# A change to a kernel

A Trainium2 kernel in raw Bass. Each change is traced through the code before it is run; then its result is given, and at the end why.

## The inputs

From the reference program:

~~~python
D_MODEL = 1024
BATCH = 1
SEQ = 512
DEPTH = 1
DEC_BATCH = 1
DEC_SEQ = 32
PAST_LEN = 128
CHUNK = 64
N_HEADS = D_MODEL // 128
HEAD_DIM = 64
V_DIM = 2 * HEAD_DIM
QK_WIDTH = N_HEADS * 2 * HEAD_DIM
V_WIDTH = N_HEADS * V_DIM
ROT_DIM = HEAD_DIM // 4
ROPE_THETA = 500000.0
ATTN_SCALE = HEAD_DIM ** -0.5
Q_BLOCK = 128
POOL_WINDOWS = (2, 4, 8, 16)
N_POOL_GROUPS = 4
POOL_WIDTH = D_MODEL // 2
POOL_GROUP_DIM = POOL_WIDTH // N_POOL_GROUPS
POOL_BUF = max(POOL_WINDOWS) - 1
N_EXPERT_GROUPS = 4
EXPERTS_PER_GROUP = 4
N_EXPERTS = N_EXPERT_GROUPS * EXPERTS_PER_GROUP
EXPERT_TOP_K = 2
EXPERT_HIDDEN = D_MODEL // 2
IN_WIDTH = POOL_WIDTH + 2 * QK_WIDTH + V_WIDTH + 2 * D_MODEL
IN_SPLITS = (POOL_WIDTH, POOL_WIDTH + QK_WIDTH, POOL_WIDTH + 2 * QK_WIDTH, POOL_WIDTH + 2 * QK_WIDTH + V_WIDTH)
RMS_EPS = 1e-6
kernel_name = 'hybrid_pool_diffattn_hiermoe_stream_step'
~~~

The reference program's inputs, by name, type and shape:

~~~text
x_prompt: float32 [1, 512, 1024]
x_sample: float32 [1, 32, 1024]
cache_k: float32 [1, 1, 128, 8, 128]
cache_v: float32 [1, 1, 128, 8, 128]
state_pool: float32 [1, 1, 15, 512]
norm_mix_g: float32 [1, 1024]
w_in: float32 [1, 1024, 5632]
b_gate: float32 [1, 2048]
lambda_q1: float32 [1, 64]
lambda_k1: float32 [1, 64]
lambda_q2: float32 [1, 64]
lambda_k2: float32 [1, 64]
subln_g: float32 [1, 128]
pool_w: float32 [1, 4, 128, 128]
pool_scale: float32 [1, 512]
w_pool_branch: float32 [1, 512, 1024]
w_attn_branch: float32 [1, 1024, 1024]
w_out: float32 [1, 1024, 1024]
norm_ffn_g: float32 [1, 1024]
w_router_group: float32 [1, 1024, 4]
b_router_group: float32 [1, 4]
w_router_expert: float32 [1, 4, 1024, 4]
b_router_expert: float32 [1, 4, 4]
w_expert_gate: float32 [1, 16, 1024, 512]
w_expert_up: float32 [1, 16, 1024, 512]
w_expert_down: float32 [1, 16, 512, 1024]
final_norm_g: float32 [1024]
~~~

## The kernel

This version passes the check below. Parts that the changes do not touch are left out, as marked.

~~~python
import math
from contextlib import ExitStack
import concourse.bass as bass
import numpy as np
from concourse import mybir
F32 = mybir.dt.float32
F32R = mybir.dt.float32r
I32 = mybir.dt.int32
ALU = mybir.AluOpType
ACT = mybir.ActivationFunctionType
AX = mybir.AxisListType
P = 128
D = 1024
KD = D // P
SEQ, DEC, PAST = 512, 32, 128
TOK = SEQ + DEC
HALF = TOK // 2
NT = 5
# ... lines 19 to 27 left out
EXPERTS, EG, EPG, HID = 16, 4, 4, 512
Q0, GATE0 = POOLW, POOLW + 3 * D
NEG = -1e30
CLAMP, SQ_SCALE, MAP_SCALE = 2.0 ** 100, 2.0 ** -40, 2.0 ** -9
TILES_PER_EXPERT = -(-TOK // P)
# ... lines 33 to 39 stand in the diff
RA, S, RM = 4, 4, 24
C_ID, C_COS, C_SIN, C_INV, C_TRI, C_ONE = 0, 128, 288, 448, 508, 636
C_IOTA, C_VAL, C_LIST, C_STEP, C_TILE, C_NONE, C_SLOT, C_W = (
    764, 780, 785, 795, 799, 805, 806, 934)
def constants():
# ... lines 45 to 57 left out
    c[:, C_IOTA:C_IOTA + EXPERTS] = np.arange(EXPERTS) - 99
    valid = np.ones((P, NT))
    valid[:LAST, 4] = 0
    c[:, C_VAL:C_VAL + NT] = valid[:, ORDER]
    tok = np.arange(NT * P).reshape(NT, P).T.astype(np.float32)
# ... lines 63 to 72 stand in the diff
    base0 = nc.sbuf_base
    base0 = (base0 + 63) // 64 * 64
    K = 1024
# ... lines 76 to 88 left out
    with ExitStack() as ctx:
        sem = lambda n: ctx.enter_context(nc.semaphore(n))
# ... lines 91 to 93 left out
        small = region(52 * K)
        cst = small("cst", [P, C_W])
# ... lines 96 to 104 left out
        rsx = small("rsx", [P, NT])
        mx = small("mx", [P, 2, 2])
        nb = small("nb", [P, 2, 2])
        esum = small("esum", [P, 2, 2])
        rinv = small("rinv", [P, 2, 2])
        rsa = small("rsa", [P, NT, HEADS])
        ssb = small("ssb", [P, NT, HEADS])
        shift = small("shift", [P, 2])
# ... lines 113 to 119 stand in the diff
        ydn = at("ydn", 98 * K + 128, [P, 2], I32)
        wgh = at("wgh", 98 * K, [P, NT, 2], F32R)
        wgl = at("wgl", 98 * K + 64, [P, NT, 2])
        over = small("over", [P, 1], I32)
        ids = small("ids", [P, 1], I32)
# ... lines 125 to 164 left out
        xg = r3("xg", [P, 2, D])
        xh = r3("xh", [P, KD, P], F32R)
        xl = r3("xl", [P, KD, P], F32R)
# ... lines 168 to 172 left out
        item_w = at("item_w", r3.pos[0], [P, 2, 2, NT, TILE_COLS * EXPERTS], F32R)
# ... lines 174 to 187 left out
        rawM = at("rawM", 99 * K, [P, RM, SLOT])
        r5 = region(195 * K)
        h2T = r5("h2T", [P, KD, P])
# ... lines 191 to 201 stand in the diff
        woh = [at(f"woh{i}", o * K, [P, 2, SLOT], F32R) for i, o in enumerate((99, 119))]
        wol = [at(f"wol{i}", o * K, [P, 2, SLOT], F32R) for i, o in enumerate((107, 127))]
        hb = at("hb", 187 * K, [P, 2, D])
# ... lines 205 to 209 left out
        gb = at("gb", 203 * K, [P, D])
# ... lines 211 to 217 left out
        ps = ctx.enter_context(nc.psum_tensor("ps", [P, 8, 512], F32))
        h2d = nc.dram_tensor("h2_rows", [TOK, D], F32, kind="Internal").ap()
        acc_rows = nc.dram_tensor("sum_rows", [TOK, D], F32, kind="Internal").ap()
        id_in, cst_in, w_small, x_in = sem("id_in"), sem("cst_in"), sem("w_small"), [sem(f"x_in{t}") for t in range(NT)]
        raw_in = [sem(f"raw_in{i}") for i in range(RA)]
        raw_h = [sem(f"raw_head{i}") for i in range(RA)]
        hi_done, lo_done, mm_done = sem("hi_done"), sem("lo_done"), sem("mm_done")
        dch, ach = sem("dve_chain"), sem("act_chain")
        ms_done, rt_done, xn_done, xt_mm, xt_hi, xt_lo = (sem(n) for n in (
            "ms_done", "root_done", "xn_done", "xt_mm", "xt_hi", "xt_lo"))
        st_in, st_mm, st_ev, pad_done = sem("state_in"), sem("state_mm"), sem("state_ev"), sem("pad_done")
        last_mm, ws_act, ws_dve, pool_done, dh_done, dl_done = (sem(n) for n in (
            "last_mm", "ws_act", "ws_dve", "pool_done", "pool_hi", "pool_lo"))
        out_done, lam_s, lam_e, lam_done = sem("out_done"), sem("lam_sums"), sem("lam_exp"), sem("lam_done")
        acc_mm, acc_ev, rope_done, vhi_done, vlo_done, ckv_in, kv_out = (sem(n) for n in (
            "acc_mm", "acc_ev", "rope_done", "vhi_done", "vlo_done", "ckv_in", "kv_out"))
        tr_mm, tr_hi, tr_lo, sc_mm, nb_done, exp_done, am_done, ta_mm, ath_done, atl_done, av_mm, av_ev = (
            sem(n) for n in ("tr_mm", "tr_hi", "tr_lo", "sc_mm", "nb_done", "exp_done", "am_done", "ta_mm",
                             "ath_done", "atl_done", "av_mm", "av_ev"))
        sq_done, cl_done, an_done, at_mm, at_hi, at_lo = sem("sq_done"), sem("clamp_done"), sem("an_done"), sem("at_mm"), sem("at_hi"), sem("at_lo")
        ab_sum, ab_hi, ab_lo, o_mm, o_ev = (sem(n) for n in (
            "ab_sum", "ab_hi", "ab_lo", "o_mm", "o_ev"))
        gb_in, h2_done, h2_mm, h2_ev, lg_mm, gd_done, ge_done, sel_done, pos_mm, hot_done, ls_mm, id_done, xg_clear = (
            sem(n) for n in ("gain_in", "h2_done", "h2_mm", "h2_ev", "lg_mm", "gd_done", "ge_done",
                             "sel_done", "pos_mm", "hot_done", "list_mm", "id_done", "xg_clear"))
        eps_done, warm_chain, dec_done = sem("eps_done"), sem("warm_chain"), sem("dec_done")
        cum_done, gb_mm, gb_ev, gate_done = sem("cum_done"), sem("gate_mm"), sem("gate_ev"), sem("gate_done")
        sp_go = sem("sp_go")
        m_raw = [sem(f"m_raw{i}") for i in range(RM)]
        m_hi, m_lo, m_mm, p_go, xg_mm, xg_hi, xg_lo = (sem(n) for n in (
            "m_hi", "m_lo", "m_mm", "pool_go", "xg_mm", "xg_hi", "xg_lo"))
        si_done, hid_done, hid_mm, hid_hi, hid_lo, y_ev = (sem(n) for n in (
            "silu_done", "hid_done", "hid_mm", "hid_hi", "hid_lo", "y_ev"))
        g_in = [sem(f"gather_in{i}") for i in range(2)]
        y_out = [sem(f"y_out{i}") for i in range(2)]
# ... lines 253 to 259 stand in the diff
        acc_in, wgt_done, lw_mm, lw_done = sem("acc_in"), sem("wgt_done"), sem("lw_mm"), sem("lw_done")
        y15_sum, rs15, y15_done = sem("last_sum"), sem("last_scale"), sem("last_done")
        g_ch, s_ch = sem("gather_copy"), sem("scatter_copy")
        id_m = cst[:, C_ID:C_ID + P]
        col = lambda t: slice(P * t, P * t + P) if t < 4 else slice(TOK - P, TOK)
        w_in = a["w_in"][0]
        def columns(w, c0, rows0, rows=4):
# ... lines 267 to 331 left out
        def _(sp):
# ... lines 333 to 340 left out
            sp.dma_start(x[0:LAST, 4, :], xp[SEQ - LAST:SEQ]).then_inc(x_in[4], 16)
# ... lines 342 to 344 left out
            sp.dma_start(cst[:, P:C_W], a["cst"][:, P:C_W]).then_inc(cst_in, 16)
# ... lines 346 to 364 left out
            def load_head(n, h, q):
                sp.wait_ge(lo_done, n - RA + 1)
                sp.sem_inc(sp_go, 1)
# ... lines 368 to 376 left out
            def head_loads(h):
                g = h - 1
                for q in range(4):
# ... lines 380 to 384 left out
                    if q == 0:
# ... lines 386 to 388 left out
                        sp.sem_inc(sp_go, 1)
                        for k in range(2):
                            sp.dma_start(ckv[:, k, :], a[("cache_k", "cache_v")[k]][0, 0, :, g + 1, :]).then_inc(ckv_in, 16)
            def head_out(g):
                sp.wait_ge(rope_done, g + 1)
                sp.sem_inc(sp_go, 1)
# ... lines 395 to 409 left out
            sp.dma_start(gb[:], a["norm_ffn_g"][0].partition_broadcast(P)).then_inc(gb_in, 16)
# ... lines 411 to 441 left out
            sp.wait_ge(h2_done, NT)
            sp.dma_start(gb[:], a["final_norm_g"].partition_broadcast(P)).then_inc(gb_in, 16)
            for par in range(2):
                sp.wait_ge(y_out[par], Y0[par])
# ... lines 446 to 448 left out
            def next_load(slot, e, c, n):
                sp.wait_ge(m_lo, n - RM + 1)
                sp.sem_inc(sp_go, 1)
# ... lines 452 to 456 left out
            sp.wait_ge(id_done, 1)
            more = sp.value_load(over[0:1, 0:1], min_val=0, max_val=1)
            with sp.If(more > 0):
                with sp.Fori(0, (ROWS - EXPERTS) // 2) as eh:
                    first = sp.snap((2 * eh) % EXPERTS)
# ... lines 462 to 466 left out
            sp.wait_ge(y_out[0], 16 * pairs + Y0[0])
            for t in range(4):
                sp.dma_start(fy[:, t], acc_rows[P * t:P * (t + 1)]).then_inc(fy_in[t], 16)
                if t == 0:
                    sp.dma_start(fy[LAST:P, 4], acc_rows[SEQ:TOK]).then_inc(fy_in[4], 16)
# ... lines 472 to 477 left out
            sp.wait_ge(y_out[1], 16 * pairs + Y0[1] + 16)
        @block.gpsimd
        def _(pool):
            def gather(i, par, c=None):
                c = i if c is None else c
                pool.tensor_copy(idn[:, par:par + 1], idi[:, bass.ds(c, 1)]).then_inc(g_ch, 1)
                pool.wait_ge(g_ch, i - 1)
                pool.sem_inc(p_go, 1)
# ... lines 486 to 489 left out
            def scatter(i, ip, par, c=None):
                c = i if c is None else c
                pool.tensor_copy(ydn[:, par:par + 1], idi[:, bass.ds(c, 1)]).then_inc(s_ch, 1)
                pool.wait_ge(s_ch, i + 1)
                pool.sem_inc(p_go, 1)
                pool.wait_ge(y_ev, 2 * i + 3)
                pool.sem_inc(p_go, 1)
                pool.wait_ge(y_out[1 - par], 16 * ip + Y0[1 - par] + 16 * par)
                pool.sem_inc(p_go, 1)
                pool.indirect_dma_start(acc_rows[:, :], bass.IndirectOffsetOnAxis(ap=ydn[:, par:par + 1], axis=0),
# ... lines 500 to 512 stand in the diff
                else:
# ... lines 514 to 520 stand in the diff
            for par in range(2):
                fetch(par, idi[:, par:par + 1])
            pool.wait_ge(acc_in, 16 * NT)
            pool.wait_ge(id_done, 1)
            more = pool.value_load(over[0:1, 0:1], min_val=0, max_val=1)
            def pair(ip, ahead=None):
# ... lines 527 to 533 stand in the diff
            with pool.Fori(0, EXPERTS // 2 - 2) as ip:
                pair(ip)
            pair(EXPERTS // 2 - 2, pool.snap(more * -2 * EXTRA + ROWS - 2))
            with pool.If(more > 0):
# ... lines 538 to 544 stand in the diff
            pool.sem_inc(p_go, 1)
            pool.indirect_dma_start(xg[:, 0, :], None, acc_rows[:, :],
                                    bass.IndirectOffsetOnAxis(ap=idi[:, ROWS - 1:ROWS], axis=0),
# ... lines 548 to 551 left out
            pool.indirect_dma_start(o["y_prompt"][0], bass.IndirectOffsetOnAxis(ap=idi[:, ROWS - 1:ROWS], axis=0),
                                    yb[:, 0, :], None, bounds_check=SEQ - 1, oob_is_err=False).then_inc(y_out[1], 16)
            pool.indirect_dma_start(o["y_sample"][0], bass.IndirectOffsetOnAxis(ap=ids[:], axis=0),
                                    yb[:, 0, :], None, bounds_check=DEC - 1, oob_is_err=False).then_inc(y_out[1], 16)
        @block.scalar
        def _(act):
            def hi(n, w=None):
# ... lines 559 to 573 left out
                nc.scalar.activation(split_slot(n)[0][:, 0:w], rawA[:, n % RA, 0:w], ACT.Copy).then_inc(hi_done, 1)
# ... lines 575 to 579 left out
            def root(rows, t, scratch, done, src=x):
                roots[0] += 1
                nc.scalar.activation(scratch, src[rows, t, :], ACT.Square, accum_out=rsx[rows, t:t + 1]).then_inc(ach, 1)
                act.wait_ge(ach, roots[0])
                nc.scalar.activation(rsx[rows, t:t + 1], rsx[rows, t:t + 1], ACT.Sqrt, scale=1.0 / D,
                                     bias=eps[rows]).then_inc(done, 1)
# ... lines 586 to 591 left out
            act.dma_start(cst[:, C_ID:C_ID + P], a["cst"][:, C_ID:C_ID + P]).then_inc(id_in, 16)
            act.dma_start(gb[:], a["norm_mix_g"][0].partition_broadcast(P)).then_inc(gb_in, 16)
# ... lines 594 to 598 left out
            def rows_hi(t):
                act.wait_ge(xt_mm, t + 1)
                b, n0, c0 = X_BANKS[t], P if t < 4 else DEC, P * t
                v = ps[:, b:b + 2, :].rearrange("p b (k n) -> p b k n", k=4)[:, :, :, P - n0:P]
                if t == 4:
                    nc.scalar.activation(dec_hi.rearrange("p (b k) n -> p b k n", b=2), v, ACT.Copy)
                nc.scalar.activation(hTh[:, :, c0:c0 + n0].rearrange("p (b k) n -> p b k n", b=2), v,
                                     ACT.Copy).then_inc(xt_hi, 1)
# ... lines 607 to 615 left out
            nc.scalar.activation(U[:, :, BUF + SEQ:US], ps[:, 6, :].rearrange("p (g n) -> p g n", g=4)[:, :, 0:BUF],
                                 ACT.Copy).then_inc(st_ev, 1)
# ... lines 618 to 620 left out
            for j, (stage, i, chunks) in enumerate(jobs):
# ... lines 622 to 631 left out
                if stage == "u":
# ... lines 633 to 635 left out
                    nc.scalar.activation(U[:, 2 * i:2 * i + 2, US:UW], acc[:, :, 1, n1:HALF], ACT.Copy).then_inc(ws_act, 1)
                elif stage == "gA":
# ... lines 638 to 641 left out
                    if i == 1:
                        act.wait_ge(pool_done, 1)
                        nc.scalar.activation(ddh[:], dd[:], ACT.Copy).then_inc(dh_done, 1)
                elif stage == "last":
                    nc.scalar.activation(pst[96:P, :, :], ps[96:P, b:b + 2, :], ACT.Copy).then_inc(ws_act, 1)
# ... lines 647 to 652 left out
            def hi_head(q, n, rnd, w=WH):
# ... lines 654 to 659 left out
                nc.scalar.activation(wh[:, sl, 0:w], rawA[:, sl, 0:w], ACT.Copy).then_inc(hi_done, 1)
            def evacuate(h):
                for t in range(NT):
# ... lines 663 to 670 left out
                    nc.scalar.activation(qkv[:, t, :], ps[:, t, 0:384], ACT.Copy).then_inc(acc_ev, 1)
# ... lines 672 to 675 left out
            def step(g, s, split_next=None):
# ... lines 677 to 686 left out
                if 1 <= s <= NT:
                    kb = s if s < NT else 2
                    act.wait_ge(ta_mm, NT * g + s)
                    nc.scalar.activation(ath[:, 0:kb, :], ps[:, 7, 0:kb * P].rearrange("p (k n) -> p k n", k=kb),
                                         ACT.Copy).then_inc(ath_done, 1)
# ... lines 692 to 703 left out
            def attend(g, nxt, gate_blocks={}):
# ... lines 705 to 710 left out
                nc.scalar.activation(vh[:, NT, :], ckv[:, 1, :], ACT.Copy).then_inc(vhi_done, 1)
                act.wait_ge(tr_mm, 2 * g + 1)
                nc.scalar.activation(qh[:, 0:SEQ], ps[:, 5, :], ACT.Copy)
                nc.scalar.activation(kh[:], ps[:, 6, :], ACT.Copy).then_inc(tr_hi, 1)
                act.wait_ge(tr_mm, 2 * g + 2)
                nc.scalar.activation(qh[:, SEQ:TOK], ps[:, 7, LAST:P], ACT.Copy)
                nc.scalar.activation(kth[:], ps[:, 7, P:3 * P], ACT.Copy).then_inc(tr_hi, 1)
# ... lines 718 to 725 left out
            def gate_block(b):
# ... lines 727 to 730 left out
                nc.scalar.activation(gate[:, b, :].rearrange("p (h n) -> p h n", h=2),
                                     ps[:, 2 * (b % 2):2 * (b % 2) + 2, 0:HALF], ACT.Copy).then_inc(gb_ev, 1)
            act.sem_inc(sq_done, NT)
# ... lines 734 to 736 left out
            def head(h, w_next=WH):
                n = H0 + 4 * h
                first = isinstance(h, int) and h == 1
# ... lines 740 to 771 left out
            for t in range(NT):
# ... lines 773 to 775 left out
                nc.scalar.activation(hTh[:, :, c0:c0 + n0].rearrange("p (b k) n -> p b k n", b=2), v,
                                     ACT.Copy, scale=sbg[:, 0:1]).then_inc(at_hi, 1)
# ... lines 778 to 782 left out
            for m in range(4):
                split_to(AB0 + 2 * m + (4 if m < 3 else 5))
                act.wait_ge(ab_sum, m + 1)
                nc.scalar.activation(mh[:, 2 * m:2 * m + 2, :], mA[:, 2 * m:2 * m + 2, :], ACT.Copy).then_inc(ab_hi, 1)
            nc.scalar.activation(decm_hi, mA[:, :, SEQ:TOK], ACT.Copy).then_inc(ab_hi, 1)
            split_to(NCH - 1)
            def m_hi_split(n, par, c, rnd, first=False):
# ... lines 790 to 795 left out
                nc.scalar.activation(wh[:, (c + 1) % S, :], rawM[:, slot, :], ACT.Copy).then_inc(m_hi, 1)
            for s in range(2 * NT):
# ... lines 798 to 808 left out
                nc.scalar.activation(h2T[:, 4 * (s % 2):4 * (s % 2) + 4, :],
                                     ps[:, 4 + s % 2, :].rearrange("p (k n) -> p k n", k=4), ACT.Copy).then_inc(h2_ev, 1)
                if m:
                    act.wait_ge(ach, roots[0])
                    act.wait_ge(eps_added, 1)
                    nc.scalar.activation(rsx[:, i:i + 1], ssx[:, t, 1:2], ACT.Sqrt, bias=ssx[:, t, 0:1]).then_inc(rt_done, 1)
                if s in (NT + 1, NT + 2):
                    m_hi_split(s - NT - 1, 0, s - NT - 1, 0, first=True)
            m_hi_split(2, 0, 2, 0, first=True)
# ... lines 818 to 825 stand in the diff
                i = 2 * ip + par
                n0 = 24 * ip + 12 * par
                row = bass.ds(i, 1) if row is None else slice(row, row + 1)
                def ahead(c):
                    if final and c >= 12:
                        return
                    if c < 12:
                        m_hi_split(n0 + c, par, c, ip)
                    else:
                        m_hi_split(n0 + c, 1 - par, c - 12, ip + par)
                for c in range(3, 7):
                    ahead(c)
                for half in range(2):
                    act.wait_ge(m_mm, n0 + 4 * half + 5)
                    act.wait_ge(hid_done, 2 * i + half + 1)
                    nc.scalar.activation(hsl[:, 256 * half:256 * half + 256], ps[:, half, 0:256], ACT.Silu).then_inc(si_done, 1)
                    for c in ((7, 8) if half == 0 else (10,)):
                        ahead(c)
                    act.wait_ge(hid_mm, 2 * i + half + 1)
                    nc.scalar.activation(hh[:, 2 * half:2 * half + 2, :],
                                         ps[:, 4, 256 * half:256 * half + 256].rearrange("p (k n) -> p k n", k=2),
                                         ACT.Copy).then_inc(hid_hi, 1)
                    for c in ((9,) if half == 0 else (11, 12)):
                        ahead(c)
                if final:
                    return
                rows_hi(i + 1, 1 - par)
                for c in (13, 14):
                    ahead(c)
                act.wait_ge(m_mm, n0 + 13)
                act.wait_ge(y_out[par], Y0[par] + 16 * ip)
                act.wait_ge(lw_done, 1)
                for b in range(2):
                    nc.scalar.activation(yb[:, par, 512 * b:512 * b + 512], ps[:, 5 + b, :], ACT.Copy,
                                         scale=lw[:, row]).then_inc(y_ev, 1)
# ... lines 861 to 867 stand in the diff
            with act.If(more > 0):
                with act.Fori(EXPERTS // 2 - 1, ROWS // 2 - 1) as ip:
                    for par in range(2):
                        item(ip, par)
# ... lines 872 to 893 left out
            nc.scalar.activation(yb[:, 0, 0:512], xg[:, 1, 0:512], ACT.Copy, scale=root15[:]).then_inc(y15_done, 1)
            final_root(4)
        @block.vector
        def _(dve):
            V = nc.vector
            links = [0]
            def link(ins, base=0):
                links[0] += 1
                ins.then_inc(dch, 1)
                dve.wait_ge(dch, base + links[0])
            def lo(n):
# ... lines 905 to 907 left out
                V.tensor_tensor(l[:, 0:w], rawA[:, n % RA, 0:w], h[:, 0:w].bitcast(F32),
                                ALU.subtract).then_inc(lo_done, 1)
# ... lines 910 to 914 left out
            V.memset(eps[:], EPS).then_inc(eps_done, 1)
            V.memset(U[:, :, 0:BUF], 0.0).then_inc(pad_done, 1)
            V.memset(shift[:, 0:1], math.log(MAP_SCALE))
# ... lines 918 to 924 stand in the diff
                v = ps[:, b:b + 2, :].rearrange("p b (k n) -> p b k n", k=4)[:, :, :, P - n0:P]
                oh = hTh[:, :, c0:c0 + n0].bitcast(F32).rearrange("p (b k) n -> p b k n", b=2)
                ol = hTl[:, :, c0:c0 + n0].rearrange("p (b k) n -> p b k n", b=2)
# ... lines 928 to 937 left out
            for t in range(NT):
# ... lines 939 to 944 left out
                V.tensor_tensor(ol, v, oh, ALU.subtract).then_inc(xt_lo, 1)
# ... lines 946 to 955 left out
            V.scalar_tensor_tensor(out=nlam[:], in0=lame[:, 1:2], scalar=-LAM_INIT, in1=lame[:, 0:1],
                                   op0=ALU.add, op1=ALU.subtract).then_inc(lam_done, 1)
# ... lines 958 to 981 left out
            for j, (stage, i, chunks) in enumerate(jobs):
# ... lines 983 to 989 left out
                if stage == "last":
                    dve.wait_ge(dh_done, 1)
                    V.tensor_tensor(ddl[:], dd[:], ddh[:].bitcast(F32), ALU.subtract).then_inc(dl_done, 1)
# ... lines 993 to 1007 left out
            def lo_head(q, n, w=WH):
                sl = (H0 + q) % S
                dve.wait_ge(hi_done, n + 1)
                V.tensor_tensor(wl[:, sl, 0:w], rawA[:, sl, 0:w], wh[:, sl, 0:w].bitcast(F32),
                                ALU.subtract).then_inc(lo_done, 1)
            per_head = 3 + 5 * NT
            per_tail = 4
            def clamp(g, part, lk):
                tiles = slice(0, 3) if part == 0 else slice(3, NT)
                dve.wait_ge(av_ev, NT * g + (3 if part == 0 else NT))
# ... lines 1018 to 1021 left out
            def step(g, s, lk, join=None):
                if 1 <= s <= NT:
# ... lines 1024 to 1030 left out
                    V.scalar_tensor_tensor(out=a0, in0=a1, scalar=ratio[:, t % 2:t % 2 + 1], in1=a0,
                                           op0=ALU.mult, op1=ALU.add).then_inc(am_done, 1)
                if join is not None:
                    join_sample(join)
                if s < NT:
# ... lines 1036 to 1039 left out
                    for m in range(2):
                        lk(V.tensor_reduce(mx[:, s % 2, m:m + 1], ps[:, 5 + m, 0:n], AX.X, ALU.max))
                        V.scalar_tensor_tensor(out=nb[:, s % 2, m:m + 1], in0=mx[:, s % 2, m:m + 1], scalar=-SCALE,
                                               in1=shift[:, m:m + 1], op0=ALU.mult, op1=ALU.add).then_inc(nb_done, 1)
                if 1 <= s <= NT:
                    kb = s if s < NT else 2
                    dve.wait_ge(ath_done, NT * g + s)
                    V.tensor_tensor(atl[:, 0:kb, :], ps[:, 7, 0:kb * P].rearrange("p (k n) -> p k n", k=kb),
                                    ath[:, 0:kb, :].bitcast(F32), ALU.subtract).then_inc(atl_done, 1)
            def join_sample(g):
                dve.wait_ge(acc_ev, NT * (g + 1))
                V.tensor_tensor(qkv[LAST:P, 4, :], ps[2 * DEC:LAST, 4, 0:384], qkv[LAST:P, 4, :],
                                ALU.add).then_inc(dec_done, 1)
            def rope(g, lk):
# ... lines 1054 to 1064 left out
                V.tensor_tensor(x2, tmp[2], tmp[3], ALU.add).then_inc(rope_done, 1)
            def attend(g, nxt, lk):
                dve.wait_ge(vhi_done, g + 1)
                V.tensor_tensor(vl[:, 0:NT, :], qkv[:, :, 2 * P:3 * P], vh[:, 0:NT, :].bitcast(F32), ALU.subtract)
                V.tensor_tensor(vl[:, NT, :], ckv[:, 1, :], vh[:, NT, :].bitcast(F32), ALU.subtract).then_inc(vlo_done, 1)
                dve.wait_ge(tr_hi, 2 * g + 1)
                V.tensor_tensor(ql[:, 0:SEQ], ps[:, 5, :], qh[:, 0:SEQ].bitcast(F32), ALU.subtract)
                V.tensor_tensor(kl[:], ps[:, 6, :], kh[:].bitcast(F32), ALU.subtract).then_inc(tr_lo, 1)
                dve.wait_ge(tr_hi, 2 * g + 2)
                V.tensor_tensor(ql[:, SEQ:TOK], ps[:, 7, LAST:P], qh[:, SEQ:TOK].bitcast(F32), ALU.subtract)
                V.tensor_tensor(ktl[:], ps[:, 7, P:3 * P], kth[:].bitcast(F32), ALU.subtract).then_inc(tr_lo, 1)
# ... lines 1076 to 1086 left out
            def head(h, w_next=WH):
                n = H0 + 4 * h
                first = isinstance(h, int) and h == 1
# ... lines 1090 to 1121 left out
            V.tensor_scalar(rsa[:], rsa[:], P * EPS * SQ_SCALE, None, ALU.add).then_inc(ms_done, 1)
# ... lines 1123 to 1130 left out
            for t in range(NT + 1):
                if t:
                    dve.wait_ge(at_hi, t)
                    v, oh, ol = rows_lo(t - 1, 2 * ((t - 1) % 4))
                    V.scalar_tensor_tensor(out=ol, in0=v, scalar=sbg[:, 0:1], in1=oh, op0=ALU.mult,
                                           op1=ALU.subtract).then_inc(at_lo, 1)
            V.memset(decm[:, 0:2 * DEC].bitcast(F32), 0.0)
            for m in range(4):
# ... lines 1139 to 1145 left out
                V.tensor_tensor(mA[:, 2 * m:2 * m + 2, :], mA[:, 2 * m:2 * m + 2, :], gt[:], ALU.add).then_inc(ab_sum, 1)
                dve.wait_ge(ab_hi, m + 1)
                V.tensor_tensor(ml[:, 2 * m:2 * m + 2, :], mA[:, 2 * m:2 * m + 2, :],
                                mh[:, 2 * m:2 * m + 2, :].bitcast(F32), ALU.subtract).then_inc(ab_lo, 1)
            dve.wait_ge(ab_hi, 5)
            dve.wait_ge(ab_lo, 4)
            V.tensor_copy(decm_lo, ml[:, :, SEQ:TOK].bitcast(F32)).then_inc(ab_lo, 1)
            split_to(NCH - 1)
            def add_half(s):
# ... lines 1155 to 1157 left out
                if t < 4:
                    V.tensor_tensor(x[:, t, hs], ps[:, s % 4, :], x[:, t, hs], ALU.add).then_inc(o_ev, 1)
                else:
                    link(V.tensor_tensor(x[LAST:P, t, hs], ps[2 * DEC:LAST, s % 4, :], x[LAST:P, t, hs], ALU.add))
                    V.tensor_tensor(x[LAST:P, t, hs], ps[LAST:P, s % 4, :], x[LAST:P, t, hs], ALU.add).then_inc(o_ev, 1)
            def normal_rows(i):
# ... lines 1164 to 1172 stand in the diff
                V.scalar_tensor_tensor(out=hb[:, i % 2, :], in0=x[:, t, :], scalar=rsx[:, i:i + 1], in1=gb[:],
                                       op0=ALU.mult, op1=ALU.mult).then_inc(h2_done, 1)
            def m_lo_split(c):
                dve.wait_ge(m_hi, c + 1)
                sl = (c + 1) % S
                V.tensor_tensor(wl[:, sl, :], rawM[:, c, :], wh[:, sl, :].bitcast(F32), ALU.subtract).then_inc(m_lo, 1)
            bc = lambda r, n: r.unsqueeze(2).broadcast_to([P, NT, n])
# ... lines 1180 to 1186 stand in the diff
            for i in range(NT):
                if i == NT - 1:
                    normal_rows(i - 1)
# ... lines 1190 to 1198 left out
                if 1 <= i < NT - 1:
                    normal_rows(i - 1)
                if 2 <= i < 4:
# ... lines 1202 to 1208 stand in the diff
            iota = cst[:, C_IOTA:C_IOTA + EXPERTS].unsqueeze(1).broadcast_to([P, NT, EXPERTS])
            gl, el = lg[:, :, 0:EG], lg[:, :, EG:20]
            def first_max(src, n, m, onehot, scratch):
                link(V.tensor_reduce(m, src, AX.X, ALU.max))
# ... lines 1213 to 1218 left out
            link(V.tensor_scalar(ra[0][:, :, 0:EG], ra[0][:, :, 0:EG], -NEG, NEG, ALU.mult, ALU.add))
            link(V.tensor_tensor(ra[1][:].rearrange("p t (g e) -> p t g e", g=EG), el.rearrange("p t (g e) -> p t g e", g=EG),
                                 ra[0][:, :, 0:EG].unsqueeze(3).broadcast_to([P, NT, EG, EPG]), ALU.add))
            first_max(ra[1][:], EXPERTS, m1, chosen[:, 0], ra[3][:])
            link(V.scalar_tensor_tensor(out=ra[2][:], in0=chosen[:, 0], scalar=2 * NEG, in1=ra[1][:], op0=ALU.mult, op1=ALU.add))
# ... lines 1224 to 1236 stand in the diff
            V.tensor_tensor(oht[:, :, :, TAIL:], chosen[:, :, :, :EXPERTS - TAIL], kt(values, EXPERTS - TAIL), ALU.mult)
            link(V.tensor_tensor(oht[:, :, :, :TAIL], chosen[:, :, :, EXPERTS - TAIL:], kt(values, TAIL), ALU.mult))
            dve.wait_ge(pos_mm, 1)
# ... lines 1240 to 1247 left out
                V.tensor_tensor(item_hot[:, k], ge[:, k].unsqueeze(3).broadcast_to([P, NT, TILE_COLS, EXPERTS]),
                                oht[:, k].unsqueeze(2).broadcast_to([P, NT, TILE_COLS, EXPERTS]), ALU.mult)
            for k in range(2):
# ... lines 1251 to 1264 stand in the diff
            link(V.tensor_tensor(rt[:, 4, :], rt[:, 4, :], rt[:, 3, :], ALU.mult))
            link(V.reciprocal(rt[:, 4, :], rt[:, 4, :]))
            link(V.tensor_copy(wgt[:, :, 0], rt[:, 4, :]))
            link(V.tensor_tensor(wgt[:, :, 1], rt[:, 4, :], rt[:, 12, :], ALU.mult))
            link(V.tensor_copy(wgh[:], wgt[:]))
# ... lines 1270 to 1281 stand in the diff
                n0 = 24 * ip + 12 * par
                def ahead(c):
                    if final and c >= 12:
                        return
                    slot = (12 * par + c) % RM
                    dve.wait_ge(m_hi, n0 + c + 1)
                    sl = (c + 1) % S
                    V.tensor_tensor(wl[:, sl, :], rawM[:, slot, :], wh[:, sl, :].bitcast(F32),
                                    ALU.subtract).then_inc(m_lo, 1)
                for c in range(3, 7):
                    ahead(c)
                for half in range(2):
                    hs = slice(256 * half, 256 * half + 256)
                    kk = slice(2 * half, 2 * half + 2)
                    dve.wait_ge(si_done, 2 * i + half + 1)
                    V.tensor_tensor(hid[:, hs], ps[:, half, 256:512], hsl[:, hs], ALU.mult).then_inc(hid_done, 1)
                    for c in ((7, 8) if half == 0 else (10,)):
                        ahead(c)
                    dve.wait_ge(hid_hi, 2 * i + half + 1)
                    V.tensor_tensor(hl[:, kk, :], ps[:, 4, hs].rearrange("p (k n) -> p k n", k=2),
                                    hh[:, kk, :].bitcast(F32), ALU.subtract).then_inc(hid_lo, 1)
                    for c in ((9,) if half == 0 else (11, 12)):
                        ahead(c)
                if final:
                    return
                rows(i + 1)
# ... lines 1308 to 1320 stand in the diff
            with dve.Fori(0, EXPERTS // 2 - 1) as ip:
                for par in range(2):
                    item(ip, par)
            with dve.If(more > 0):
                with dve.Fori(EXPERTS // 2 - 1, ROWS // 2 - 1) as ip:
# ... lines 1326 to 1341 left out
            for b in range(2):
                hs = slice(512 * b, 512 * b + 512)
                dve.wait_ge(m_mm, 24 * ip + 24 + b)
                V.scalar_tensor_tensor(out=yb[:, 1, hs], in0=ps[:, 5 + b, :], scalar=lw[:, ROWS - 1:ROWS], in1=xg[:, 0, hs],
                                       op0=ALU.mult, op1=ALU.add).then_inc(y15_sum, 1)
# ... lines 1347 to 1349 left out
            V.tensor_scalar(sum15[:, 0:1], sum15[:, 0:1], 1.0 / D, EPS, ALU.mult, ALU.add).then_inc(rs15, 1)
            dve.wait_ge(f_rt, 4)
            V.reciprocal(root15[:], root15[:]).then_inc(rs15, 1)
            dve.wait_ge(rs15, 2)
            V.tensor_scalar(yb[:, 0, 512:D], xg[:, 1, 512:D], root15[:], None, ALU.mult).then_inc(y15_done, 1)
# ... lines 1355 to 1357 left out
        def _(pe):
            T = nc.tensor
# ... lines 1360 to 1648 left out
            turn_half(2 * NT - 1)
            idle_products(IDLE[1], 2, *chunk)
            logits_half(2 * NT - 1)
# ... lines 1652 to 1664 stand in the diff
                for t in range(NT):
                    ins = T.matmul(ps[:, 4, 0:ROWS], slot_hot[:, k, t, :],
                                   item_hot[:, k, t].rearrange("p j e -> p (j e)")[:, TAIL:TAIL + ROWS],
                                   start=(k == t == 0), stop=(k == 1 and t == NT - 1))
            ins.then_inc(ls_mm, 1)
# ... lines 1670 to 1680 stand in the diff
                    pe.wait_ge(m_lo, n0 + c + 1)
                    for kk in range(2):
                        k = 2 * (c % 4) + kk
                        wc = slice(512 * kk, 512 * kk + 512)
                        ins = three(ps[:, c // 4, :], xh[:, k, :], xl[:, k, :], wh[:, (c + 1) % S, wc], wl[:, (c + 1) % S, wc],
                                    k == 0, k == KD - 1)
                    ins.then_inc(m_mm, 1)
                def turn_hidden(half):
                    pe.wait_ge(hid_done, 2 * i + half + 2)
                    for k in range(2 * half, 2 * half + 2):
                        ins = T.transpose(ps[:, 4, P * k:P * k + P], hid[:, P * k:P * k + P], id_m)
                    ins.then_inc(hid_mm, 1)
                def down(k, banks=(0, 1)):
                    c = 8 + k
                    pe.wait_ge(m_lo, n0 + c + 1)
                    for b in banks:
                        wc = slice(512 * b, 512 * b + 512)
                        ins = three(ps[:, 5 + b, :], hh[:, k, :], hl[:, k, :], wh[:, (c + 1) % S, wc], wl[:, (c + 1) % S, wc],
# ... lines 1699 to 1707 stand in the diff
                up(7)
                pe.wait_ge(hid_lo, 2 * i + 1)
                pe.wait_ge(y_ev, 2 * i + 1)
                down(0)
                turn_hidden(1)
                down(1)
                if not final:
                    gathered(ip + par, 1 - par, i + 1)
                pe.wait_ge(hid_lo, 2 * i + 2)
                for banks in ((0,), (1,)) if final else ((0, 1),):
                    down(2, banks)
                    down(3, banks)
            pe.sem_inc(m_mm, 1)
            pe.wait_ge(id_done, 1)
# ... lines 1722 to 1724 left out
            for part in range(2):
                for k in range(2):
                    for t in range(NT):
                        ins = T.matmul(ps[:, 4, ROWS:2 * ROWS], slot_hot[:, k, t, :], item_w[:, part, k, t, TAIL:TAIL + ROWS],
# ... lines 1729 to 1735 stand in the diff
                with pe.Fori(EXPERTS // 2 - 1, ROWS // 2 - 1) as ip:
                    for par in range(2):
                        item(ip, par)
# ... lines 1739 to 1766 left out
~~~

## The check

Each version is built for the chip and then run in the instruction-level simulator with its race detector on. The run must end, and the outputs must be finite and agree with the reference within bounds. A version can fail by a data race, a semaphore race, a deadlock, NaN or inf, wrong values, a read of memory that it has not written, or a refusal by the build. The simulator fills memory that was never written with NaN and refuses most reads of bytes that still belong to an earlier tile. The race detector takes semaphore waits and drains, with what follows from them, as order. Queue order serves between TensorE's matmuls and transposes, except in the row-tile case below; on another engine it does not order a compute instruction's write after an earlier compute instruction's read, whatever the distance. It also counts as data races, when nothing orders them, two engines on one PSUM bank and 32-partition quadrant, reads included; two matmuls from different row tiles of one tiling mode into one bank and quadrant; and two Pool instructions in which different Q7 cores both read or both write the same 16 partitions, the cores being counted from each operand's start partition. A wait on an engine's compute instruction covers its earlier compute instructions. Most reads of SBUF or PSUM bytes last written under another tensor's name are refused, padding included.

## Change 1, to the kernel above

~~~diff
--- before.py
+++ after.py
@@ -33,7 +33,7 @@
 ROWS = TILES_PER_EXPERT * EXPERTS
 TILE_COLS = TILES_PER_EXPERT + 1
 TAIL = 2
-NO_ROW = 2048
+NO_ROW = 1024
 UW = BUF + SEQ + BUF + DEC
 US = BUF + SEQ + BUF
 SLOT = 1024
@@ -63,10 +63,9 @@
     tok[:, 4] = np.arange(SEQ - LAST, TOK)
     tok, valid = tok[:, ORDER], valid[:, ORDER]
     for k in range(2):
-        c[:, C_LIST + NT * k:C_LIST + NT * (k + 1)] = valid * (2 * tok + k + 1)
+        c[:, C_LIST + NT * k:C_LIST + NT * (k + 1)] = valid * (tok - NO_ROW)
     c[:, C_STEP:C_STEP + TILES_PER_EXPERT - 1] = P * np.arange(1, TILES_PER_EXPERT)
     c[:, C_TILE:C_TILE + TILE_COLS] = np.arange(TILE_COLS) % TILES_PER_EXPERT
-    c[:, C_NONE] = NO_ROW + 1 + np.arange(P)
     c[:, C_SLOT:C_SLOT + P] = np.arange(P)
     return c
 def build(nc, a, o):
@@ -113,7 +112,6 @@
         ratio = small("ratio", [P, 2])
         wgt = small("wgt", [P, NT, 2])
         idi = small("idi", [P, ROWS + 2], I32)
-        ydi = small("ydi", [P, ROWS + 2], I32)
         wr = small("wr", [P, KD, EG + EXPERTS])
         rb = small("rb", [P, EG + EXPERTS])
         idn = small("idn", [P, 2], I32)
@@ -191,11 +189,9 @@
         lg = r5("lg", [P, NT, EG + EXPERTS])
         ra = [r5(f"ra{i}", [P, NT, EXPERTS]) for i in range(4)]
         chosen = r5("chosen", [P, 2, NT, EXPERTS])
-        cum = r5("cum", [P, NT + 1, EXPERTS])
         pk = r5("pk", [P, 2, NT])
         pj = r5("pj", [P, 2, NT])
         ge = r5("ge", [P, 2, NT, TILE_COLS])
-        lv = r5("lv", [P, ROWS])
         lw = r5("lw", [P, ROWS])
         rt = r5("rt", [P, 16, NT])
         assert r5.pos[0] <= 203 * K, r5.pos[0]
@@ -253,7 +249,7 @@
         Y0 = (3 * 16, 2 * 16)
         EXTRA = (ROWS - EXPERTS) // 2
         LAST_SQUARES = 3 * NT + 3 + 1
-        eps_added, rs_last = sem("eps_added"), sem("rs_last")
+        eps_added = sem("eps_added")
         fy_in = [sem(f"fy_in{i}") for i in range(NT)]
         f_out, f_rt, f_done = (sem(n) for n in ("f_out", "f_root", "f_done"))
         ids_done = sem("ids_done")
@@ -500,13 +496,6 @@
                                         yb[:, par, :], None, bounds_check=TOK - 1, oob_is_err=False,
                                         compute_op=ALU.add).then_inc(y_out[par], 16)
             for i, t in enumerate(ORDER):
-                if i == NT - 1:
-                    pool.wait_ge(y_out[i % 2], 16 * (i // 2))
-                    pool.sem_inc(p_go, 1)
-                    pool.wait_ge(rs_last, 1)
-                    pool.tensor_scalar(hb[:, i % 2, :], x[:, t, :], rsx[:, i:i + 1], None, ALU.mult).then_inc(xg_clear, 1)
-                    pool.wait_ge(xg_clear, 1)
-                    pool.tensor_tensor(hb[:, i % 2, :], hb[:, i % 2, :], gb[:], ALU.mult).then_inc(h2_done, 1)
                 pool.wait_ge(h2_done, i + 1)
                 if t < 4:
                     pool.dma_start(h2d[t * P:(t + 1) * P], hb[:, i % 2, :]).then_inc(y_out[i % 2], 16)
@@ -514,7 +503,7 @@
                     pool.dma_start(h2d[SEQ:TOK], hb[LAST:P, i % 2, :]).then_inc(y_out[i % 2], 16)
             pool.wait_ge(o_mm, 2 * NT)
             pool.memset(xg[:], 0.0).then_inc(xg_clear, 1)
-            pool.wait_ge(xg_clear, 2)
+            pool.wait_ge(xg_clear, 1)
             for par in range(2):
                 pool.wait_ge(y_out[par], Y0[par])
             pool.wait_ge(id_done, 1)
@@ -527,7 +516,7 @@
                 for par in range(2):
                     i = 2 * ip + par
                     c = None if ahead is None else ahead + par
-                    pool.wait_ge(xg_mm, i + 1)
+                    pool.wait_ge(xg_mm, i + 2)
                     pool.sem_inc(p_go, 1)
                     gather(i + 2, par, c)
                     scatter(i, ip, par)
@@ -538,7 +527,7 @@
                 with pool.Fori(EXPERTS // 2 - 1, ROWS // 2 - 1) as ip:
                     pair(ip)
             ip = pool.snap(more * EXTRA + EXPERTS // 2 - 1)
-            pool.wait_ge(xg_mm, 2 * ip + 1)
+            pool.wait_ge(xg_mm, 2 * ip + 2)
             pool.sem_inc(p_go, 1)
             scatter(2 * ip, ip, 0, ROWS - 2)
             pool.wait_ge(y_out[0], 16 * ip + Y0[0] + 16)
@@ -818,8 +807,13 @@
             act.wait_ge(gd_done, 1)
             nc.scalar.activation(rt[:, 8:13, :], rt[:, 8:13, :], ACT.Exp).then_inc(ge_done, 1)
             warm(ACT.Silu)
+            def first_rows_hi():
+                for b in range(2):
+                    act.wait_ge(xg_mm, b + 1)
+                    nc.scalar.activation(xh[:, 4 * b:4 * b + 4, :], ps[:, 2 + b, :].rearrange("p (k n) -> p k n", k=4),
+                                         ACT.Copy).then_inc(xg_hi, 1)
             def rows_hi(i, par):
-                act.wait_ge(xg_mm, i + 1)
+                act.wait_ge(xg_mm, i + 2)
                 nc.scalar.activation(xh[:].rearrange("p (b k) n -> p b k n", b=2),
                                      ps[:, 2:4, :].rearrange("p b (k n) -> p b k n", k=4), ACT.Copy).then_inc(xg_hi, 1)
             def item(ip, par, row=None, final=False):
@@ -861,7 +855,7 @@
             act.sem_inc(y_ev, 1)
             act.wait_ge(id_done, 1)
             more = act.value_load(over[0:1, 0:1], min_val=0, max_val=1)
-            rows_hi(0, 0)
+            first_rows_hi()
             with act.Fori(0, EXPERTS // 2 - 1) as ip:
                 for par in range(2):
                     item(ip, par)
@@ -918,7 +912,6 @@
             V.memset(shift[:, 1:2], 0.0)
             V.memset(dec[:, 0:2 * DEC].bitcast(F32), 0.0)
             V.memset(idi[:, ROWS:ROWS + 2], 0)
-            V.memset(ydi[:, ROWS:ROWS + 2], 0)
             dve.wait_ge(gb_in, 16)
             def rows_lo(t, b):
                 n0, c0 = P if t < 4 else DEC, P * t
@@ -1164,9 +1157,6 @@
                 t = ORDER[i]
                 dve.wait_ge(o_ev, NT + i + 1)
                 dve.wait_ge(rt_done, NT + 2 + i)
-                if i == NT - 1:
-                    V.reciprocal(rsx[:, i:i + 1], rsx[:, i:i + 1]).then_inc(rs_last, 1)
-                    return
                 link(V.reciprocal(rsx[:, i:i + 1], rsx[:, i:i + 1]))
                 if i >= 2:
                     dve.wait_ge(y_out[i % 2], 16 * (i // 2))
@@ -1180,7 +1170,6 @@
             raw = lambda bank: ps[:, bank, 0:NT * 20].rearrange("p (t n) -> p t n", t=NT)
             for s in range(NT):
                 add_half(s)
-            V.memset(cum[:, 0, :], 0.0)
             dve.wait_ge(ach, 2 * NT)
             V.tensor_scalar(ssx[:, :, 0], ssx[:, :, 0], EPS, None, ALU.add).then_inc(eps_added, 1)
             dve.wait_ge(gb_in, 32)
@@ -1202,7 +1191,6 @@
                     m_lo_split(i - 2)
             normal_rows(NT - 1)
             dve.wait_ge(lg_mm, 2 * NT)
-            dve.wait_ge(rs_last, 1)
             link(V.tensor_tensor(lg[:, NT - 1, :], raw(7)[:, NT - 1, :], lg[:, NT - 1, :], ALU.add))
             link(V.scalar_tensor_tensor(out=lg[:, NT - 1, :], in0=lg[:, NT - 1, :], scalar=rsx[:, NT - 1:NT], in1=rb[:],
                                         op0=ALU.mult, op1=ALU.add))
@@ -1224,13 +1212,6 @@
             first_max(ra[2][:], EXPERTS, m2, chosen[:, 1], ra[3][:])
             link(V.tensor_tensor(ra[1][:], chosen[:, 0], chosen[:, 1], ALU.add))
             V.tensor_tensor(ra[1][:], ra[1][:], bc(cst[:, C_VAL:C_VAL + NT], EXPERTS), ALU.mult).then_inc(sel_done, 1)
-            dve.wait_ge(sel_done, 1)
-            link(V.tensor_copy(cum[:, 1, :], ra[1][:, 0, :]))
-            for t in range(1, NT):
-                ins = V.tensor_tensor(cum[:, t + 1, :], cum[:, t, :], ra[1][:, t, :], ALU.add)
-                if t < NT - 1:
-                    link(ins)
-            ins.then_inc(cum_done, 1)
             kt = lambda r, n: r.unsqueeze(3).broadcast_to([P, 2, NT, n])
             row = lambda c, n: cst[:, c:c + n].unsqueeze(1).unsqueeze(1).broadcast_to([P, 2, NT, n])
             values = cst[:, C_LIST:C_LIST + 2 * NT].rearrange("p (k t) -> p k t", k=2)
@@ -1251,14 +1232,13 @@
                 ins = V.tensor_tensor(slot_hot[:, k], pk[:, k].unsqueeze(2).broadcast_to([P, NT, P]),
                                       cst[:, C_SLOT:C_SLOT + P].unsqueeze(1).broadcast_to([P, NT, P]), ALU.is_equal)
                 ins.then_inc(hot_done, 1)
-            link(V.tensor_reduce(rt[:, 7, 0:1], ps[:, 7, 80:96], AX.X, ALU.max))
+            dve.wait_ge(cum_done, 1)
+            link(V.tensor_reduce(rt[:, 7, 0:1], ps[:, 6, 128:128 + EXPERTS], AX.X, ALU.max))
             V.tensor_scalar(over[:], rt[:, 7, 0:1], float(P), None, ALU.is_gt)
             V.tensor_tensor(rt[:, 8:12, :].rearrange("p g t -> p t g"), gl, bc(gmax, EG), ALU.subtract)
             V.tensor_tensor(rt[:, 12, :], m2, m1, ALU.subtract).then_inc(gd_done, 1)
             dve.wait_ge(ls_mm, 1)
-            link(V.tensor_scalar(lv[:], ps[:, 4, 0:ROWS], 0.5, cst[:, C_NONE:C_NONE + 1], ALU.is_lt, ALU.mult))
-            link(V.scalar_tensor_tensor(out=ydi[:, 0:ROWS], in0=ps[:, 4, 0:ROWS], scalar=-1.0, in1=lv[:], op0=ALU.add, op1=ALU.add))
-            V.tensor_scalar(idi[:, 0:ROWS], ydi[:, 0:ROWS], 1, None, ALU.logical_shift_right).then_inc(id_done, 1)
+            V.tensor_scalar(idi[:, 0:ROWS], ps[:, 4, 0:ROWS], float(NO_ROW), None, ALU.add).then_inc(id_done, 1)
             dve.wait_ge(ge_done, 1)
             link(V.tensor_reduce(rt[:, 3, :], rt[:, 8:12, :].rearrange("p g t -> p t g"), AX.X, ALU.add))
             link(V.tensor_scalar(rt[:, 4, :], rt[:, 12, :], 1.0, None, ALU.add))
@@ -1270,12 +1250,13 @@
             link(V.tensor_tensor(wgl[:], wgt[:], wgh[:].bitcast(F32), ALU.subtract))
             for part, w in ((0, wgh[:].bitcast(F32)), (1, wgl[:])):
                 for k in range(2):
-                    ins = V.scalar_tensor_tensor(out=item_w[:, part, k], scalar=0.5,
+                    ins = V.scalar_tensor_tensor(out=item_w[:, part, k], scalar=-0.5,
                                                  in0=item_hot[:, k].bitcast(F32).rearrange("p t j e -> p t (j e)"),
                                                  in1=w[:, :, k].unsqueeze(2).broadcast_to([P, NT, TILE_COLS * EXPERTS]),
-                                                 op0=ALU.is_gt, op1=ALU.mult)
+                                                 op0=ALU.is_lt, op1=ALU.mult)
             ins.then_inc(wgt_done, 1)
-            link(V.tensor_scalar(ids[:], ydi[:, ROWS - 1:ROWS], -2.0 * SEQ, None, ALU.add))
+            dve.wait_ge(id_done, 1)
+            link(V.tensor_scalar(ids[:], idi[:, ROWS - 1:ROWS], -float(SEQ), 2.0, ALU.add, ALU.mult))
             V.tensor_scalar(ids[:], ids[:], 1, None, ALU.logical_shift_right).then_inc(ids_done, 1)
             def item(ip, par, final=False):
                 i = 2 * ip + par
@@ -1308,13 +1289,17 @@
                 for c in (13, 14):
                     ahead(c)
             def rows(i):
-                dve.wait_ge(xg_hi, i + 1)
+                dve.wait_ge(xg_hi, i + 2)
                 V.tensor_tensor(xl[:].rearrange("p (b k) n -> p b k n", b=2),
                                 ps[:, 2:4, :].rearrange("p b (k n) -> p b k n", k=4),
                                 xh[:].bitcast(F32).rearrange("p (b k) n -> p b k n", b=2), ALU.subtract).then_inc(xg_lo, 1)
             m_lo_split(2)
             dve.sem_inc(hid_done, 1)
-            rows(0)
+            for b in range(2):
+                dve.wait_ge(xg_hi, b + 1)
+                ks = slice(4 * b, 4 * b + 4)
+                V.tensor_tensor(xl[:, ks, :], ps[:, 2 + b, :].rearrange("p (k n) -> p k n", k=4), xh[:, ks, :].bitcast(F32),
+                                ALU.subtract).then_inc(xg_lo, 1)
             dve.wait_ge(lw_mm, 1)
             V.tensor_copy(lw[:], ps[:, 4, ROWS:2 * ROWS]).then_inc(lw_done, 1)
             more = dve.value_load(over[0:1, 0:1], min_val=0, max_val=1)
@@ -1652,13 +1637,15 @@
             idle_products(IDLE[2], 2, *chunk)
             pe.wait_ge(sel_done, 1)
             ones, tri = cst[:, C_ONE:C_ONE + P], cst[:, C_TRI:C_TRI + P]
-            T.matmul(ps[:, 7, 0:NT * EXPERTS], tri, ra[1][:].rearrange("p t e -> p (t e)"), start=True, stop=False,
-                     skip_group_check=True)
-            pe.wait_ge(cum_done, 1)
-            T.matmul(ps[:, 7, 0:NT * EXPERTS], ones, cum[:, 0:NT, :].rearrange("p t e -> p (t e)"), start=False, stop=True,
-                     skip_group_check=True)
-            T.matmul(ps[:, 7, NT * EXPERTS:(NT + 1) * EXPERTS], ones, cum[:, NT, :], start=True, stop=True,
-                     skip_group_check=True).then_inc(pos_mm, 1)
+            picked = ra[1][:].rearrange("p t e -> p (t e)")
+            T.matmul(ps[:, 7, 0:NT * EXPERTS], tri, picked, start=True, stop=False, skip_group_check=True)
+            for d in range(1, NT):
+                ins = T.matmul(ps[:, 7, d * EXPERTS:NT * EXPERTS], ones, picked[:, 0:(NT - d) * EXPERTS], start=False,
+                               stop=d == NT - 1, skip_group_check=True)
+            ins.then_inc(pos_mm, 1)
+            for t in range(NT):
+                ins = T.matmul(ps[:, 6, 128:128 + EXPERTS], ones, ra[1][:, t, :], start=t == 0, stop=t == NT - 1)
+            ins.then_inc(cum_done, 1)
             idle_products(IDLE[3], 2, *chunk)
             for k in range(2):
                 pe.wait_ge(hot_done, k + 1)
@@ -1670,11 +1657,17 @@
             idle_products(IDLE[4], 2, *slots)
             def gathered(ip, par, i):
                 pe.wait_ge(g_in[par], 16 * (ip + 1))
-                pe.wait_ge(xg_lo, i)
+                if isinstance(i, int) and i == 0:
+                    for b in range(2):
+                        for k in range(4 * b, 4 * b + 4):
+                            ins = T.transpose(ps[:, 2 + b, P * (k % 4):P * (k % 4 + 1)], xg[:, par, P * k:P * k + P], id_m)
+                        ins.then_inc(xg_mm, 1)
+                    return
+                pe.wait_ge(xg_lo, i + 1)
                 for k in range(KD):
                     ins = T.transpose(ps[:, 2 + k // 4, P * (k % 4):P * (k % 4 + 1)], xg[:, par, P * k:P * k + P], id_m)
                 ins.then_inc(xg_mm, 1)
-            def item(ip, par, final=False):
+            def item(ip, par, final=False, first=False):
                 i = 2 * ip + par
                 n0 = 24 * ip + 12 * par
                 def up(c):
@@ -1699,9 +1692,12 @@
                                     k == 0, k == 3)
                     if not (final and k == 2):
                         ins.then_inc(m_mm, 1)
-                pe.wait_ge(xg_lo, i + 1)
                 pe.wait_ge(hid_done, 2 * i + 1)
                 for c in range(6):
+                    if first and c == 0:
+                        pe.wait_ge(xg_lo, 1)
+                    elif c == (2 if first else 0):
+                        pe.wait_ge(xg_lo, i + 2)
                     up(c)
                 turn_hidden(0)
                 up(6)
@@ -1729,7 +1725,9 @@
                                        start=(part == k == t == 0), stop=(part == k == 1 and t == NT - 1))
             ins.then_inc(lw_mm, 1)
             idle_products(IDLE[5], 7, *slots)
-            with pe.Fori(0, EXPERTS // 2 - 1) as ip:
+            item(0, 0, first=True)
+            item(0, 1)
+            with pe.Fori(1, EXPERTS // 2 - 1) as ip:
                 for par in range(2):
                     item(ip, par)
             with pe.If(more > 0):
~~~

### Trace

1. The hunks in order.
- `NO_ROW` goes from 2048 to 1024, `C_LIST` holds `valid * (tok - NO_ROW)` and the `C_NONE` column is no longer filled.
- `ydi`, `cum` and `lv` go, as does semaphore `rs_last`.
- Pool loses its own normalisation of the last tile, and `xg_clear` is awaited at 1.
- Pool's `xg_mm` waits rise by one.
- ACT, DVE and PE split item 0's transposes over banks 2 and 3 with two increments each of `xg_mm`, `xg_hi` and `xg_lo`.
- DVE now runs the whole of `normal_rows(NT - 1)`.
- The prefix sum moves from DVE's `cum` to PE matmuls, with counts in bank 6, columns 128:144, and `cum_done` raised by PE.
- `idi`, `item_w` and `ids` follow the new encoding.
- PE unrolls items 0 and 1.

2. Encoding. Does token 0 collide with an empty slot? Its list value is 0 - 1024 = -1024, token 543 gives -481, and an empty slot sums to 0. `idi` becomes 0, 543 and 1024. The printed scatter has `bounds_check=TOK - 1`, which is 543, so 1024 is dropped, and the final `SEQ - 1` drops it too. Magnitudes reach 1024, where the old ones reached 1088, so the F32R operands need no more bits than before. No collision occurs.

3. `item_w` compares with `op0=ALU.is_lt` and scalar -0.5. Chosen entries lie in -1024..-481 and give 1; zero or minus zero gives 0. The weights are unchanged.

4. `ids`: `(idi - 512) * 2`, then a logical shift right by 1. Token 512 gives 0 and 543 gives 31. Token 0 gives -1024, which shifts to 2^31 - 512 and exceeds `DEC - 1`. An empty slot gives 512, also above 31. The read of `idi` follows `dve.wait_ge(id_done, 1)`, and `link` orders the shift. `idi[:, 0:ROWS]` is written by one PSUM-sourced `tensor_scalar` after `ls_mm`, a legal VectorE read.

5. Pool's removed block carried waits on `y_out[0]` at 32 and on `rs_last`. DVE at i=4 reaches `if i >= 2: dve.wait_ge(y_out[i % 2], 16 * (i // 2))`, which is 32, the stores of tiles 0 and 2, so `hb[:, 0]` is free. The reciprocal is under `link`, so the later logits read of `rsx[:, NT - 1:NT]` is ordered without `rs_last`. Pool's `h2_done` 5 now comes from DVE alone, and SP overwrites `gb` only after `h2_done` reaches NT. Pool's memset of `xg` is the only printed increment of `xg_clear`, so 1 is right.

6. Prefix sum. `tri` writes bank 7, 0:80, with start. For d=1, columns 16:80 receive `picked[0:64]`; for d=4, columns 64:80 receive `picked[0:16]`. Tile t therefore collects tiles t-1 down to 0: tile 0 none, tile 2 tiles 1 and 0, tile 4 all four earlier ones. That is the exclusive sum. Each d>0 matmul lands on columns whose bits the first one set; the Trainium skill's PSUM page says such a matmul adds.

7. Counts in bank 6. Does start=True destroy the logits that share the bank? The `raw` lambda covers columns 0:100, and the flag clears bits, not data. DVE's logits reads precede `sel_done`, on which PE waits, so no DVE access is in flight in bank 6. After `pos_mm` DVE works on bank 7 while PE writes bank 6, which is a different bank. DVE reads 128:144 only after `cum_done`. PE's next printed bank-6 writes are in `down`, behind `id_done`, which DVE raises later than that read. The five matmuls sum every tile, and `ones` puts the total on all partitions, so `over` has its old meaning.

8. Lifetime of `ra[1]`. PE now reads it beyond `pos_mm`, in the count matmuls, whereas formerly `pos_mm` ended PE's use. Does DVE rewrite `ra[1]` between `dve.wait_ge(pos_mm, 1)` and `cum_done`? The printed writes there go to `item_hot`, `slot_hot` and, before it, `oht`. Lines 1240 to 1247 are left out and may hold scratch writes. The printed lines show no conflict, so this remains the open place.

9. The deadlock question for counts: PE raises `cum_done` before it waits for `hot_done`, and DVE waits for `cum_done` after raising `hot_done`. Neither depends on the other in a circle.

10. Item 0, banks. PE transposes k 0..3 into bank 2 and raises `xg_mm` to 1, then k 4..7 into bank 3 and raises it to 2. ACT reads bank 2 at 1 and bank 3 at 2. DVE reads bank 2 at `xg_hi` 1, when ACT has left it, and bank 3 at 2. No two engines meet on one bank. The call site of `gathered` for item 0 is in left-out lines 1722 to 1724.

11. Item 0, operands. `up(0)` and `up(1)` use k 0..3 and follow `xg_lo` 1; `up(2)` follows `xg_lo` 2 and uses k 4..7. ACT and DVE write the other half of `xh` and `xl` meanwhile, so the bytes are disjoint.

12. Later counts. Item 1: `gathered(0, 1, 1)` waits `xg_lo` 2 and raises `xg_mm` to 3; `rows_hi(1)` waits 3 and makes `xg_hi` 3; `rows(1)` waits 3 and makes `xg_lo` 3; item 1's `up(0)` waits i+2 = 3. Item 6: 8 at every stage. Pool before refilling `xg` for i+2 waits i+2, so item 0 needs 2, both halves. The tail waits 2*ip+2, which is item 2*ip fully transposed.

13. Loop bounds. PE runs items 0 and 1 directly, then ip 1..6, giving items 0..13 like DVE and ACT with ip 0..6. `item(0, 1)` calls `gathered(1, 0, 2)`, waiting `g_in[0]` at 32, the second gather into slot 0. `hid_done` is awaited before `xg_lo` now; DVE's `dve.sem_inc(hid_done, 1)` precedes its `xg_hi` waits, so nothing cycles.

14. Space shrinks by `cum` and `lv` in `r5`, so the assert at 203 K still holds. `lw` and `rt` move down inside `r5`; their printed first uses after the move are still preceded by writes under those names.

15. Weighing: the encoding, the shifted counts and the bank split all close. The riskiest new access is PE's read of `ra[1]` in the count matmuls; `ins.then_inc(cum_done, 1)` with DVE's wait closes the printed side, and only left-out scratch writes could make it a race. A pass is the forecast.

Verdict before the run: it passes the check (chance of passing: 77 in 100).

### Result

The version passed the check. It also gave the right result on a Trainium2 chip.

## Why change 1 passed

A near version failed with a data race:

~~~text
RaceCondition: Single-core race (core 0)
READ(xh_109) without proper synchronization with prior op WRITE(xh_109) which is Activation instruction #517, but this READ is only synchronized with Activation instructions through #516.
Prior Instruction I-2227 : ACT Activation wait:S[xg_mm]>=R[Activation_tmp_2224] out=[dt.float32r@xh_109_set:[[1024, 128], [1, 1024]]] in=[dt.float32@ps_set+1024:[[4096, 128], [1, 1024]], 0, 1, 0] func=ActivationFunctionType.Copy  update:S[xg_hi]++1
[cut]
~~~

From that version to this one:

~~~diff
--- before.py
+++ after.py
@@ -1658,5 +1658,5 @@
             def gathered(ip, par, i):
                 pe.wait_ge(g_in[par], 16 * (ip + 1))
-                if isinstance(i, int):
+                if isinstance(i, int) and i == 0:
                     for b in range(2):
                         for k in range(4 * b, 4 * b + 4):
@@ -1668,5 +1668,5 @@
                     ins = T.transpose(ps[:, 2 + k // 4, P * (k % 4):P * (k % 4 + 1)], xg[:, par, P * k:P * k + P], id_m)
                 ins.then_inc(xg_mm, 1)
-            def item(ip, par, final=False):
+            def item(ip, par, final=False, first=False):
                 i = 2 * ip + par
                 n0 = 24 * ip + 12 * par
@@ -1695,7 +1695,7 @@
                 pe.wait_ge(hid_done, 2 * i + 1)
                 for c in range(6):
-                    if c == 0:
-                        pe.wait_ge(xg_lo, i + 1)
-                    if c == 2:
+                    if first and c == 0:
+                        pe.wait_ge(xg_lo, 1)
+                    elif c == (2 if first else 0):
                         pe.wait_ge(xg_lo, i + 2)
                     up(c)
@@ -1726,5 +1726,7 @@
             ins.then_inc(lw_mm, 1)
             idle_products(IDLE[5], 7, *slots)
-            with pe.Fori(0, EXPERTS // 2 - 1) as ip:
+            item(0, 0, first=True)
+            item(0, 1)
+            with pe.Fori(1, EXPERTS // 2 - 1) as ip:
                 for par in range(2):
                     item(ip, par)
~~~

The likeliest break is PE's wait before it reads `xh` and `xl`. Item 0 raises `xg_lo` twice, once per bank. Every later item raises it once, so item i's operands are complete at i + 2.

The near version put item 0's split waits on all items: `pe.wait_ge(xg_lo, i + 1)` at c == 0 and `i + 2` only at c == 2. For item 1 the first wait asks for 2, which item 0's second half already gives. `up(0)` could then read `xh` before `rows_hi(1, ...)` had written it.

The message fits. The unsynchronised write is an ACT Copy over all 1024 columns of `xh_109`, waiting on `xg_mm` against a register: the loop's `rows_hi`, not the 512-column `first_rows_hi`. The reader is not named; it is likely one of PE's `up` matmuls.

Here `elif c == (2 if first else 0):` makes every later item wait for i + 2 before `up(0)`: 3 for item 1, 8 for item 6. Only `item(0, 0, first=True)` waits for 1 and then 2, and its `up(0)` and `up(1)` use k 0 to 3, exactly the first half. That arithmetic comes from the code; that an earlier count orders nothing later comes from the message.

The trace in hindsight. The forecast was right. Steps 11 and 12 decided it: the half-by-half operands of item 0, and "item 1's up(0) waits i+2 = 3", the wait that the near version lacked. The last step nevertheless ranked the count matmuls' read of `ra[1]` as the riskiest access, not this wait.

Step 11 is wrong in one detail: `up(2)` uses only k 4 and 5, and `up(3)` uses k 6 and 7. Both come after the wait for `xg_lo` 2, so the step's conclusion stands.

Step 8 rested on left-out lines for scratch writes to `ra[1]`, and step 10 on a left-out call of `gathered` for item 0. The pass settles both for this version: the detector found no conflict there, and the counts came out right. The chip run was right as well, in the run reported.

To carry over. When one item's handoff is split into two semaphore increments and later items keep one, recompute each consumer's wait for the first item and for a later one, and check that the later item's first read cannot be met by the previous item's count.
